# A change to a kernel

A Trainium2 kernel in raw Bass. Each change is traced through the code before it is run; then its result is given, and at the end why.

## The inputs

From the reference program:

~~~python
D_MODEL = 1024
BATCH = 1
SEQ = 512
DEPTH = 1
N_META = 16
EPS = 1e-6
NEG = -1e30
M_HEADS = 8
M_DQK = 64
M_DV = 128
M_CHUNK = 64
A_HEADS = 8
A_NOPE = 128
A_ROPE = 64
A_DV = 128
Q_LORA = 256
KV_LORA = 128
ROPE_THETA = 10000.0
Q_BLOCK = 128
N_EXPERTS = 32
TOP_K = 4
D_FF = 1024
SWIGLU_ALPHA = 1.702
SWIGLU_LIMIT = 7.0
MOE_BLOCK = 128
IN_SIZES = (M_HEADS * M_DQK, M_HEADS * M_DQK, M_HEADS * M_DV, M_HEADS * M_DV,
            2 * M_HEADS, 2 * M_HEADS, Q_LORA, KV_LORA, A_ROPE, 2 * D_MODEL)
D_IN = sum(IN_SIZES)
IN_OFFSETS = tuple(int(s) for s in np.cumsum(IN_SIZES)[:-1])
kernel_name = 'hybrid_mlstm_mla_moe_encoder'
_drawn_inputs = setup_inputs
def setup_inputs(seed: int = 0) -> dict:
    key = jax.random.key(seed)
    ks = jax.random.split(key, 22)
    f32 = jnp.float32
    def nrm(k, shape, scale):
        return jax.random.normal(k, shape, f32) * scale
    def gain(k, shape):
        return 1.0 + 0.02 * jax.random.normal(k, shape, f32)
    f_bias = jnp.linspace(3.0, 6.0, M_HEADS, dtype=f32)[None, None, :]
    return {
        'x': nrm(ks[0], (BATCH, SEQ, D_MODEL), 1.0),
        'meta_tokens': nrm(ks[1], (N_META, D_MODEL), 1.0),
        'norm_mix': gain(ks[2], (DEPTH, D_MODEL)),
        'w_in': nrm(ks[3], (DEPTH, D_MODEL, D_IN), D_MODEL ** -0.5),
        'm_b_i': nrm(ks[4], (DEPTH, 2, M_HEADS), 0.1),
        'm_b_f': f_bias + nrm(ks[5], (DEPTH, 2, M_HEADS), 0.1),
        'm_norm': gain(ks[6], (DEPTH, M_HEADS, M_DV)),
        'w_m_proj': nrm(ks[7], (DEPTH, M_HEADS * M_DV, D_MODEL), (M_HEADS * M_DV) ** -0.5),
        'a_w_uq': nrm(ks[8], (DEPTH, Q_LORA, A_HEADS, A_NOPE + A_ROPE), Q_LORA ** -0.5),
        'a_w_ukv': nrm(ks[9], (DEPTH, KV_LORA, A_HEADS, A_NOPE + A_DV), KV_LORA ** -0.5),
        'a_norm_q': gain(ks[10], (DEPTH, Q_LORA)),
        'a_norm_kv': gain(ks[11], (DEPTH, KV_LORA)),
        'w_a_proj': nrm(ks[12], (DEPTH, A_HEADS * A_DV, D_MODEL), (A_HEADS * A_DV) ** -0.5),
        'w_out': nrm(ks[13], (DEPTH, D_MODEL, D_MODEL), D_MODEL ** -0.5),
        'norm_ffn': gain(ks[14], (DEPTH, D_MODEL)),
        'w_router': nrm(ks[15], (DEPTH, D_MODEL, N_EXPERTS), D_MODEL ** -0.5),
        'b_router': nrm(ks[16], (DEPTH, N_EXPERTS), 0.01),
        'w1': nrm(ks[17], (DEPTH, N_EXPERTS, D_MODEL, 2 * D_FF), D_MODEL ** -0.5),
        'b1': nrm(ks[18], (DEPTH, N_EXPERTS, 2 * D_FF), 0.01),
        'w2': nrm(ks[19], (DEPTH, N_EXPERTS, D_FF, D_MODEL), D_FF ** -0.5),
        'b2': nrm(ks[20], (DEPTH, N_EXPERTS, D_MODEL), 0.01),
        'norm_final': gain(ks[21], (D_MODEL,)),
    }
def setup_inputs(seed=0):
    import zlib
    import numpy as np
    out = dict(_drawn_inputs(seed))
    spreads = {}
    factors = {'m_b_i': 22.425,
     'a_norm_q': 5.521,
     'a_norm_kv': 4.253,
     'b1': 21.918,
     'b2': 25.136,
     'norm_final': 7.527,
     'm_norm': 6.429,
     'norm_ffn': 2.782,
     'b_router': 3.472}
    for name, (base, spread) in spreads.items():
        noise = np.random.default_rng([zlib.crc32(name.encode()), seed]).standard_normal(out[name].shape)
        drawn = base * np.exp(spread * noise) if base else spread * noise
        out[name] = __import__('jax').numpy.asarray(drawn.astype(out[name].dtype))
    for name, factor in factors.items():
        out[name] = (out[name] * factor).astype(out[name].dtype)
    return out
~~~

## The kernel

This version passes the check below. Parts that the changes do not touch are left out, as marked.

~~~python
import numpy as np
from contextlib import ExitStack
import concourse.bass as bass
from concourse import mybir
F32 = mybir.dt.float32
BF16 = mybir.dt.bfloat16
I32 = mybir.dt.int32
ALU = mybir.AluOpType
ACT = mybir.ActivationFunctionType
AX = mybir.AxisListType
P = 128
D = 1024
KT = D // P
T = 512
META = 16
MT = T // P
TK = T + META
H = 8
PAIRS = H // 2
DQK, DV = 64, 128
NOPE, ROPE, ADV = 128, 64, 128
QL, KVL = 256, 128
E = 32
TOPK = 4
FF = 1024
BANK = 512
SLOT = 2048
SLOTS = 12
NEG = -1e30
EPS = 1e-6
C_Q, C_K, C_V, C_O = 0, 512, 1024, 2048
C_IF, C_CQ, C_CKV, C_KR, C_G = 3072, 3104, 3360, 3488, 3552
C_MISC = C_G - C_IF
CAP = 96
TT = CAP // 32
QR = D // 4
NQ = 18
MAXOVER = T * TOPK // (CAP + 1)
OVW = 24
SPARE = CAP
ROUND = 12582912.0
AT_H, AT_END = MT + 1, 2 * MT + 1
ACT_ML, DVE_ML, DVE_AT, DVE_MX = 24, 41, 27, 1
K_ID, K_ONE, K_MF, K_MB, K_US, K_IO, K_EPS, K_HALF, K_QTR, K_SEL, K_KNO, K_END = 0, 128, 256, 384, 512, 640, 672, 673, 674, 676, 708, 836
def constant_tables():
# ... lines 46 to 63 left out
    rope = np.stack([np.tile(cos, (4, 1)), np.concatenate([-sin, sin, -sin, sin])], 1)
    dim = np.arange(ROPE)
    row, other = 32 * (dim // 16) + H + dim % 16, (dim + half) % ROPE
    rope_k = np.zeros((P, 2, TK), np.float32)
    rope_k[row, 0] = cos[dim % half]
    rope_k[row, 1] = np.where(dim < half, 1, -1)[:, None].astype(np.float32) * sin[dim % half]
    perm = np.zeros((P, 2, P), np.float32)
    for h0 in (0, ROPE):
        perm[row, 0, h0 + dim] = 1
        perm[row, 1, h0 + other] = 1
    pair = np.zeros((P, MT, TOPK, 2), np.float32)
    pair[:, :, :, 0] = (np.arange(P)[:, None] + P * np.arange(MT)[None, :])[:, :, None]
    spare = np.zeros((32, NQ, E, 2), np.float32)
    spare[:, :, :, 0] = T + np.arange(32)[:, None, None] + 32 * (np.arange(NQ) % TT)[None, :, None]
    return {"c_table": c, "c_rope": np.ascontiguousarray(rope), "c_rope_k": rope_k, "c_perm": perm, "c_pair": pair.reshape(P, -1),
            "c_spare": spare.reshape(32, -1)}
class Steps:
    def __init__(self, eng, sem, start=0, per=None):
        self.eng, self.sem, self.start, self.per, self.n = eng, sem, start, per, 0
    def did(self, ins):
        ins.then_inc(self.sem, 1)
        self.n += 1
    def settle(self):
        self.eng.wait_ge(self.sem, self.start + self.n)
    def alone(self, ins):
        self.did(ins)
        self.settle()
    def end(self):
        assert self.per is None or self.per == self.n, (self.per, self.n)
        return self.n
def program(nc, x, meta, norm_mix, w_in, m_b_i, m_b_f, m_norm, w_m_proj, w_uq, w_ukv, a_norm_q,
            a_norm_kv, w_a_proj, w_out, norm_ffn, w_router, b_router, w1, b1, w2, b2, norm_final,
            c_table, c_rope, c_rope_k, c_perm, c_pair, c_spare, out):
    with ExitStack() as ctx:
        build(ctx, nc, x, meta, norm_mix, w_in, m_b_i, m_b_f, m_norm, w_m_proj, w_uq, w_ukv,
              a_norm_q, a_norm_kv, w_a_proj, w_out, norm_ffn, w_router, b_router, w1, b1, w2, b2,
              norm_final, c_table, c_rope, c_rope_k, c_perm, c_pair, c_spare, out)
def build(ctx, nc, x, meta, norm_mix, w_in, m_b_i, m_b_f, m_norm, w_m_proj, w_uq, w_ukv, a_norm_q,
          a_norm_kv, w_a_proj, w_out, norm_ffn, w_router, b_router, w1, b1, w2, b2, norm_final,
          c_table, c_rope, c_rope_k, c_perm, c_pair, c_spare, out):
    def sb(name, cols, dt=F32, rows=P):
        return ctx.enter_context(nc.sbuf_tensor(name, [rows, cols], dt))
    def sem(name):
        return ctx.enter_context(nc.semaphore(name))
    def dram(name, shape, dt):
        return nc.dram_tensor(name, shape, dt, kind="Internal").ap()
    def view(t, at, *dims):
        n = 1
        for d in dims:
            n *= d
        v = t[:, at:at + n]
        if len(dims) == 2:
            v = v.rearrange("p (a b) -> p a b", a=dims[0])
        elif len(dims) == 3:
            v = v.rearrange("p (a b c) -> p a b c", a=dims[0], b=dims[1])
        return v
# ... lines 120 to 122 left out
    before = ct[:, K_US:K_US + P]
# ... lines 124 to 127 left out
    xs = view(x_sb, 0, MT, D)
    ring = sb("ring", SLOTS * SLOT)
    uT_sb = sb("uT_sb", KT * TK)
# ... lines 131 to 143 left out
    def col(*dims):
        n = 1
        for d in dims:
            n *= d
        at_small[0] += n
        assert at_small[0] <= 1800, at_small
        return view(small, at_small[0] - n, *dims)
# ... lines 151 to 166 left out
    PS = ctx.enter_context(nc.psum_tensor("PS", [P, 8, BANK], F32))
# ... lines 168 to 170 left out
    x_tile_in = [sem(f"x_tile_in{m}") for m in range(MT + 1)]
# ... lines 172 to 177 left out
    KA = 280
    pe_misc = sem("pe_misc")
    CKV_DONE, IF_DONE, SUM_KV_DONE, CQ_DONE, KR_DONE, SUM_Q_DONE, GATES_TURNED = range(1, 8)
# ... lines 181 to 208 left out
    tab = view(tabs, 0, TT, E, 2)
# ... lines 210 to 217 left out
    gains_in, wr_in, b1f_in, b1_ready, b1_selected, xt_ready, xt_stored, pe_xt, xtT_ready, pe_lg = map(sem, (
        "gains_in", "wr_in", "b1f_in", "b1_ready", "b1_selected", "xt_ready", "xt_stored", "pe_xt", "xtT_ready", "pe_lg"))
    ex_in, ex_ready, sel_ready, pe_pos, pos_used, xtT0_ready, wrg_ready, rows_ready, table_ready, spare_in, placed, tab_in, idx4_ready = map(sem, (
        "ex_in", "ex_ready", "sel_ready", "pe_pos", "pos_used", "xtT0_ready", "wrg_ready", "rows_ready", "table_ready", "spare_in", "placed", "tab_in", "idx4_ready"))
    g_all_ready, pe_gT, gT_ready, pe_b2, b2_added, acc_in = map(sem, ("g_all_ready", "pe_gT", "gT_ready", "pe_b2", "b2_added", "acc_in"))
    chunk_in = [sem(f"chunk_in{c}") for c in range(SLOTS)]
    xg_in, y_out = [[sem(f"{name}{n}") for n in range(2)] for name in ("xg_in", "y_out")]
    idx_ready, pe_tx, xgT_ready, w1_used, w2_used, pe_hid, hid_used = map(sem, (
        "idx_ready", "pe_tx", "xgT_ready", "w1_used", "w2_used", "pe_hid", "hid_used"))
    g_ready, s_ready, act_ready, pe_ta, actT_ready, pe_y, y_ready = map(sem, (
        "g_ready", "s_ready", "act_ready", "pe_ta", "actT_ready", "pe_y", "y_ready"))
    tabo_in, idx_ov_ready = sem("tabo_in"), sem("idx_ov_ready")
    expert_steps = sem("expert_steps")
    out_ready, out_stored = sem("out_ready"), sem("out_stored")
    def slot(n):
        return n * SLOT
    HALF = TK // 2
    w_misc = view(hm_sb, 0, KT, C_MISC)
    w_if = view(ring, slot(3), KT, P)
    perm = view(ring, slot(3) + KT * P, 2, P)
    un = view(ring, slot(4), 2, D)
    junk = view(ring, slot(5), SLOT)
    meta_sb = view(ring, slot(6), D)
    root = view(ring, slot(7), SLOT)
    zif, g_tmp, lf_hi = (view(mix_sb, (2 + n) * TK, TK) for n in range(3))
    li_row, lf_row, b_row = (view(at_sb, n * TK, TK) for n in range(3))
# ... lines 244 to 248 left out
    ORDER = (0, 1, 2, MT, 3)
    wq_s, wk_s = view(ring, slot(0), KT, P), view(ring, slot(0) + KT * P, KT, P)
    wv_s, wo_s = view(ring, slot(1), KT, 2 * DV), view(ring, slot(2), KT, 2 * DV)
    DEC = 9 * T
    def dec_f(hh, j):
        return view(ring, slot(3) + hh * DEC + j * T, T)
    def dec_b(hh, j):
        return view(ring, slot(3) + hh * DEC + (5 + j) * T, T)
    def diagonal(hh, d):
        at = slot(3) + hh * DEC + d * 5 * T
        return view(ring, at, MT, T + P)[:, :, 0:P]
# ... lines 260 to 289 left out
    wap = w_a_proj.rearrange("(k p) n -> p k n", p=P)
    wop = w_out.rearrange("(k p) n -> p k n", p=P)
    w_r = view(w_r_sb, 0, KT, E)
    gain_f, gain_l = view(at_sb, 0, D), view(at_sb, D, D)
    xt = view(hm_sb, 0, MT, D)
    xtT = [view(uT_sb, n * D, KT, P) for n in range(2)]
    sq_junk = view(uT_sb, KT * T - D, D)
    rt = [view(at_sb, 2 * D + n * MT * E, MT, E) for n in range(16)]
    (lg, gt, eq, eqn, sel, ex, rank, qn_r, drow, tmp_r) = rt[:10]
    selk, prod, prod_g = (view(at_sb, 2 * D + n * MT * E, TOPK, E) for n in range(10, 13))
    ov_cmp, ov_tmp = view(uT_sb, 0, OVW, E), view(uT_sb, D, OVW, E)
    b2_sb = view(low_sb, 1024, D)
    xg = [view(mix_sb, n * TT * QR, TT, QR) for n in range(2)]
    xgT = [view(mix_sb, (2 + n) * TT * QR, KT, CAP) for n in range(2)]
    act_sb = view(mix_sb, 4 * TT * QR, TT, QR)
    actT = view(hm_sb, 0, KT, CAP)
    y_sb = [view(hm_sb, (1 + n) * TT * QR, TT, QR) for n in range(2)]
    s_sb, g_sb = view(hm_sb, 3 * TT * QR, TT, QR), view(hm_sb, 4 * TT * QR, TT, QR)
    l_sb = view(low_sb, 0, TT, QR)
    b1_f = view(low_sb, 0, 2 * FF)
    b1_by = b1_part.rearrange("p (c n) -> p c n", c=2)
    CHUNK_SLOT = [0, 1, 2, 3, 8, 9, 10, 11, 4, 5, 6, 7]
    w1_c = [view(ring, slot(CHUNK_SLOT[c]), 2, FF) for c in range(8)]
    w2_c = [view(ring, slot(CHUNK_SLOT[8 + c]), 2, D) for c in range(4)]
    w1v = w1.rearrange("e (k p) n -> p e k n", p=P)
    w2v = w2.rearrange("e (k p) n -> p e k n", p=P)
    def bank(b):
        return PS[:, b, :]
    def group(pe, out, pairs):
        for n, (w, r) in enumerate(pairs):
            last = nc.tensor.matmul(out, w, r, start=n == 0, stop=n == len(pairs) - 1)
        return last
    def halves(b):
        return PS[:, b:b + 2, 0:HALF]
    def in_two(t):
        return t.rearrange("p (a b) -> p a b", a=2)
    def passed(eng):
        eng.sem_inc(waits_passed, 1)
    def overflow(eng):
        eng.wait_ge(table_ready, 1)
        return eng.value_load(over_i[0:1, 2 * OVW:2 * OVW + 1], min_val=0, max_val=MAXOVER)
    block = ctx.enter_context(nc.Block())
    @block.sync
    def _(sp):
        def load_x(m):
            dst, src = (xs[:, m, :], x[m * P:(m + 1) * P, :]) if m < MT else (meta_sb[0:META, :], meta)
            sp.dma_start(dst, src).then_inc(x_tile_in[m], 16)
        load_x(0)
        sp.dma_start(ct[:, :], c_table).then_inc(const_in, 16)
        load_x(1)
        load_x(MT)
# ... lines 341 to 343 left out
        sp.dma_start(w_misc[:, :, 0:C_CKV - C_IF], win[:, :, C_IF:C_CKV]).then_inc(misc_in, 16)
        sp.dma_start(rope_k, c_rope_k).then_inc(rope_in, 16)
        sp.dma_start(perm, c_perm).then_inc(rope_in, 16)
        def load_ml(i, again):
            if again:
                sp.wait_ge(pe_k, i)
            sp.dma_start(wq_s, win[:, :, bass.ds(i * P + C_Q, P)]).then_inc(ml_w[0], 16)
            sp.dma_start(wk_s, win[:, :, bass.ds(i * P + C_K, P)]).then_inc(ml_w[0], 16)
            if again:
                sp.wait_ge(pe_v, i)
            sp.dma_start(wv_s, win[:, :, bass.ds(i * (2 * DV) + C_V, 2 * DV)]).then_inc(ml_w[1], 16)
            if again:
                sp.wait_ge(pe_o, i * 2)
            sp.dma_start(wo_s, win[:, :, bass.ds(i * (2 * DV) + C_O, 2 * DV)]).then_inc(ml_w[2], 16)
# ... lines 358 to 361 left out
        def load_at(i, again):
            if again:
                sp.wait_ge(pe_av2, i)
            for k in range(2):
                for c, w0, w in ((0, 0, NOPE), (2 * NOPE, NOPE, ROPE)):
                    sp.dma_start(w_q[:, k, c:c + 2 * w].rearrange("p (h n) -> p h n", h=2),
                                 wuq[:, k, bass.ds(i * 2, 2), w0:w0 + w]).then_inc(at_w, 16)
            sp.dma_start(w_kv, wukv[:, bass.ds(i * (2 * (NOPE + ADV)), 2 * (NOPE + ADV))]).then_inc(at_w, 16)
        def load_gates(par, n, src, at, j):
            sp.dma_start(w_f[par][n], src[:, :, bass.ds(j * P + at, P)]).then_inc(gx_w[2 * par + n], 16)
        load_at(0, False)
        sp.wait_ge(decay_ready, 2 * PAIRS)
        sp.dma_start(rope_q, c_rope[:, :, 0:T]).then_inc(rope_in, 16)
        sp.wait_ge(pe_pv, 2 * PAIRS)
        for par in range(2):
# ... lines 377 to 397 left out
        sp.wait_ge(mix_ready, 2 * KT + 1)
        sp.dma_start(gain_f, norm_ffn.partition_broadcast(P)).then_inc(gains_in, 16)
        sp.dma_start(gain_l, norm_final.partition_broadcast(P)).then_inc(gains_in, 16)
        def load_w1(k, e):
            sp.dma_start(w1_c[k].rearrange("p c n -> p (c n)"),
                         w1v[:, bass.ds(e, 1), k, :].rearrange("p e n -> p (e n)")).then_inc(chunk_in[k], 16)
        def load_w2(c, e):
            sp.dma_start(w2_c[c], w2v[:, bass.ds(e, 1), 2 * c:2 * c + 2, :].rearrange("p e k n -> p (e k) n")).then_inc(chunk_in[8 + c], 16)
        def load_up(i, e):
            for k in range(KT):
                if k < KT - 1:
                    sp.wait_ge(w1_used, i * (KT - 1) + (k + 2 - KT))
                else:
                    sp.wait_ge(pe_hid, i)
                load_w1(k, e)
        def load_down(i, e):
            for c in range(4):
                if c < 3:
                    sp.wait_ge(w2_used, i * 3 + (c - 2))
                else:
                    sp.wait_ge(pe_y, i)
                load_w2(c, e)
        for k in range(KT):
            load_w1(k, 0)
        def store_xt(m):
            sp.wait_ge(xt_ready, m + 1)
            sp.dma_start(xt_rows[m * P:(m + 1) * P, :], xt[:, m, :]).then_inc(xt_stored, 16)
        for m in range(MT - 1):
            store_xt(m)
        sp.wait_ge(pe_h, 2 * MT)
        for c in range(4):
            load_w2(c, 0)
        store_xt(MT - 1)
        sp.wait_ge(placed, 16 * MT * TOPK)
        for j in range(2):
            sp.dma_start(tab[32 * j:32 * j + 32].rearrange("p q e v -> p (q e v)"),
                         tab_by[:, 0:TT].rearrange("p q e v -> p (q e v)")).then_inc(tab_in, 16)
        load_up(1, 1)
        with sp.Fori(2, E) as i:
            load_up(i, i)
            load_down(i - 1, i - 1)
        load_down(E - 1, E - 1)
        over = overflow(sp)
        with sp.If(over > 0):
            with sp.Fori(0, over) as n:
                sp.wait_ge(y_out[0], n * 48 + 24 * E)
                expert = sp.value_load(over_i[0:1, bass.ds(n, 1)], min_val=0, max_val=E - 1)
                first = sp.value_load(over_i[0:1, bass.ds(n + OVW, 1)], min_val=0, max_val=NQ - TT)
                for j in range(4):
                    sp.dma_start(tab_ov[32 * j:32 * j + 32], tab_by[:, bass.ds(first, TT), bass.ds(expert, 1), :].rearrange("p q e v -> p q (e v)")).then_inc(tabo_in, 16)
                load_up(n + E, expert)
                load_down(n + E, expert)
        sp.wait_ge(y_out[0], over * 48 + 24 * E)
        sp.wait_ge(y_out[1], 24 * E)
        for m in range(MT):
            sp.dma_start(xs[:, m, :], acc_rows[m * P:(m + 1) * P, :]).then_inc(x_tile_in[m], 16)
        for m in range(MT):
            sp.wait_ge(out_ready, m + 1)
            sp.dma_start(out[m * P:(m + 1) * P, :], xt[:, m, :]).then_inc(out_stored, 16)
        sp.wait_ge(out_stored, 16 * MT)
    @block.gpsimd
    def _(pool):
        st = Steps(pool, pool_steps)
        with nc.allow_non_contiguous_dma(reason="small vectors turned to columns"):
            pool.dma_start(g_q, a_norm_q.rearrange("(k p) -> p k", p=P)).then_inc(small_in, 16)
            pool.dma_start(g_kv, a_norm_kv.rearrange("(k p) -> p k", p=P)).then_inc(small_in, 16)
# ... lines 464 to 484 left out
        for rows in (xt_rows, acc_rows):
            pool.dma_start(rows[T:T + SPARE, :], zeros[0:SPARE, :]).then_inc(spare_zeroed, 16)
        base = st.end()
        nc.gpsimd.memset(v_sb[:, 0:MT, :, DV:DV + 1], 1.0).then_inc(ones_ready, 1)
# ... lines 489 to 492 left out
        with pool.Fori(0, PAIRS) as i:
            st = Steps(pool, pool_steps, i * 2 + base, 2)
            for hh in range(2):
                for d in range(2):
                    src = m_dram[bass.ds(i * 2 + (32 * d + hh), 1), :]
                    pool.dma_start(m_bc[:, hh, d, :], src.partition_broadcast(P)).then_inc(ml_m, 16)
            for hh in range(2):
                pool.wait_ge(hss_ready, i * 2 + (hh + 1))
# ... lines 501 to 517 left out
        st = Steps(pool, pool_steps, base_p)
        pool.dma_start(pair.rearrange("p m k v -> p (m k v)"), c_pair).then_inc(wr_in, 16)
        pool.dma_start(w_r, w_router.rearrange("(k p) n -> p k n", p=P)).then_inc(wr_in, 16)
        pool.dma_start(b_r, b_router.partition_broadcast(P)).then_inc(wr_in, 16)
        with nc.allow_non_contiguous_dma(reason="a small vector turned to columns"):
            pool.dma_start(g_ffn, norm_ffn.rearrange("(k p) -> p k", p=P)).then_inc(wr_in, 16)
        pool.wait_ge(wr_in, 64)
        nc.gpsimd.tensor_tensor(w_r, w_r, g_ffn.unsqueeze(2).broadcast_to([P, KT, E]), ALU.mult).then_inc(wrg_ready, 1)
        pool.dma_start(tab_by.rearrange("p q e v -> p (q e v)"), c_spare).then_inc(spare_in, 16)
        pool.wait_ge(ao_ready, H + 1)
        pool.dma_start(b1_f[0:E, :], b1).then_inc(b1f_in, 16)
# ... lines 529 to 537 left out
        def root_h(m):
            pool.wait_ge(sumsq_x, AT_H + m + 1)
            st.alone(nc.gpsimd.tensor_scalar(rstd[:, m:m + 1], ss[:, m:m + 1], 1.0 / D, EPS, ALU.mult, ALU.add))
            nc.gpsimd.tensor_tensor(rstd[:, m:m + 1], rstd[:, m:m + 1], half_col, ALU.pow).then_inc(rstd_ready, 1)
        def place(m):
            pool.wait_ge(rows_ready, m + 1)
            for k in range(TOPK):
                n = m * TOPK + k
                pool.indirect_dma_start(out=tab_dram, out_offset=bass.IndirectOffsetOnAxis(ap=drow_i[:, n:n + 1], axis=0),
                                        in_=pair[:, m, k, :], in_offset=None).then_inc(placed, 16)
# ... lines 548 to 557 left out
        def gather(n, idx):
            for t in range(TT):
                pool.indirect_dma_start(out=xg[n][:, t, :], out_offset=None, in_=xt_dram,
                                        in_offset=bass.IndirectOffsetOnAxis(ap=idx[t], axis=0)).then_inc(xg_in[n], 16)
        def add_rows(n, idx):
            for t in range(TT):
                pool.indirect_dma_start(out=acc_dram, out_offset=bass.IndirectOffsetOnAxis(ap=idx[:, t:t + 1], axis=0),
                                        in_=y_sb[n][:, t, :], in_offset=None, compute_op=ALU.add).then_inc(y_out[n], 16)
        def gather_expert(n, e, at):
            pool.wait_ge(pe_tx, e * 2 - 2)
            passed(pool)
            nc.gpsimd.tensor_copy(idx_g[n].unsqueeze(2), idx4[:, :, bass.ds(e, 1)]).then_inc(idx_ready, 1)
            pool.wait_ge(idx_ready, at)
            passed(pool)
            gather(n, [idx_g[n][:, t:t + 1] for t in range(TT)])
        def add_expert(n, e, at, again=True):
            pool.wait_ge(y_ready, e + 2)
            if again:
                pool.wait_ge(y_out[1 - n], (e + n) * 24)
            passed(pool)
            nc.gpsimd.tensor_copy(idx_s[n].unsqueeze(2), idx4[:, :, bass.ds(e, 1)]).then_inc(idx_ready, 1)
            pool.wait_ge(idx_ready, at)
            passed(pool)
            add_rows(n, idx_s[n])
# ... lines 582 to 584 left out
            gather(e % 2, [idx4[:, t, e:e + 1] for t in range(TT)])
        for m in range(MT):
            pool.wait_ge(b2_added, 2 * m + 2)
            pool.dma_start(acc_rows[m * P:(m + 1) * P, :], xs[:, m, :]).then_inc(acc_in, 16)
        pool.wait_ge(acc_in, 16 * MT)
        for e in range(2):
            add_expert(e, e, 2 * e + 1, e > 0)
            gather_expert(e, e + 4, 2 * e + 2)
        with pool.Fori(1, E // 2 - 2) as i:
            for n in range(2):
                add_expert(n, i * 2 + n, i * 4 + (1 + 2 * n))
                gather_expert(n, i * 2 + (4 + n), i * 4 + (2 + 2 * n))
        for e in range(E - 4, E):
            add_expert(e % 2, e, e + E - 3)
        over = overflow(pool)
        with pool.If(over > 0):
            with pool.Fori(0, over) as n:
                pool.wait_ge(idx_ov_ready, n + 1)
                pool.wait_ge(y_out[0], n * 48 + 24 * E)
                pool.wait_ge(y_out[1], 24 * E)
                passed(pool)
                gather(0, [idx_ov[:, t:t + 1] for t in range(TT)])
                pool.wait_ge(y_ready, n + (E + 2))
                passed(pool)
                add_rows(0, idx_ov)
        for m in range(MT):
            pool.wait_ge(sumsq_x, AT_END + m + 1)
            st.alone(nc.gpsimd.tensor_scalar(rstd[:, m:m + 1], ss[:, m:m + 1], 1.0 / D, EPS, ALU.mult, ALU.add))
            nc.gpsimd.tensor_tensor(rstd[:, m:m + 1], rstd[:, m:m + 1], half_col, ALU.pow).then_inc(rstd_ready, 1)
    @block.scalar
    def _(act):
        st = Steps(act, act_steps)
        with nc.allow_non_contiguous_dma(reason="a small vector turned to columns"):
            act.dma_start(g_mix, norm_mix.rearrange("(k p) -> p k", p=P)).then_inc(gain_in, 16)
        for n, m in enumerate(ORDER):
            r = P if m < MT else META
            src = xs[:, m, :] if m < MT else meta_sb[0:META, :]
            act.wait_ge(x_tile_in[m], 16)
            act.wait_ge(sumsq_x, n)
            nc.scalar.activation(junk[0:r, 0:D], src, ACT.Square, accum_out=ss[0:r, m:m + 1]).then_inc(sumsq_x, 1)
# ... lines 625 to 684 left out
            def gate_exp(par):
                act.wait_ge(pe_g, i * 4 + (2 * par + 1))
                act.wait_ge(mix_ready, i * 2 + (par + 1))
                nc.scalar.activation(sg[:, par, :], bank(7), ACT.Exp, scale=-1.0).then_inc(gexp_ready, 1)
            def turned_p(m):
                for hh in range(2):
                    act.wait_ge(pe_pt, i * 8 + (2 * m + hh + 1))
                    nc.scalar.copy(prT[hh][:, 0:MT, m * P:(m + 1) * P], bank(4 + hh).rearrange("p (a b) -> p a b", a=MT)).then_inc(ptx_ready, 1)
# ... lines 693 to 712 left out
        def square(m):
            act.wait_ge(h_out, 2 * (m + 1))
            act.wait_ge(sumsq_x, AT_H + m)
            nc.scalar.activation(sq_junk, xs[:, m, :], ACT.Square, accum_out=ss[:, m:m + 1]).then_inc(sumsq_x, 1)
        def turned_h(m):
            act.wait_ge(pe_xt, 2 * m + 2)
            if m >= 2:
                act.wait_ge(pe_lg, m - 1)
            nc.scalar.copy(xtT[m % 2][:, 4:8, :], bank(5).rearrange("p (a b) -> p a b", a=4)).then_inc(xtT_ready, 1)
        def exp_gates(m):
            act.wait_ge(ex_in, m + 1)
            nc.scalar.activation(ex[:, m, :], ex[:, m, :], ACT.Exp).then_inc(ex_ready, 1)
        def turned_gates(m):
            act.wait_ge(pe_gT, m + 1)
            nc.scalar.copy(gT[0:E, m * P:(m + 1) * P], PS[0:E, 7, 0:P]).then_inc(gT_ready, 1)
# ... lines 728 to 742 left out
        def turned_x(e, n):
            for h in range(2):
                act.wait_ge(pe_tx, e * 2 + (h + 1))
                nc.scalar.copy(xgT[n].rearrange("p (j h) (t c) -> p h t j c", h=2, t=TT)[:, h],
                               bank(3 + h)[:, 0:TT * P].rearrange("p (t j c) -> p t j c", t=TT, j=4)).then_inc(xgT_ready, 1)
        def turned_act(e):
            for h in range(2):
                act.wait_ge(pe_ta, e * 2 + (h + 1))
                nc.scalar.copy(actT.rearrange("p (j h) (t c) -> p h t j c", h=2, t=TT)[:, h],
                               bank(6 + h)[:, 0:TT * P].rearrange("p (t j c) -> p t j c", t=TT, j=4)).then_inc(actT_ready, 1)
        def sigmoid(e):
            act.wait_ge(g_ready, e + 1)
            nc.scalar.activation(s_sb, g_sb, ACT.Sigmoid, scale=1.702).then_inc(s_ready, 1)
        def y_rows(e, n, stored):
            act.wait_ge(pe_y, e + 1)
            if stored is not None:
                act.wait_ge(y_out[n], stored)
            nc.scalar.copy(y_sb[n], PS[:, 3:3 + TT, 0:QR]).then_inc(y_ready, 1)
        def select(n, column):
            nc.scalar.copy(b1_sel[n][:, :], column.broadcast_to([P, 32])).then_inc(b1_selected, 1)
# ... lines 763 to 788 left out
        turned_act(E - 1)
        y_rows(E - 1, 1, 24 * E - 48)
        over = overflow(act)
        with act.If(over > 0):
            with act.Fori(0, over) as n:
                act.wait_ge(pe_hid, n + E)
                select(0, ct[:, bass.ds(act.value_load(over_i[0:1, bass.ds(n, 1)], min_val=0, max_val=E - 1) + K_SEL, 1)])
                turned_x(n + E, 0)
                sigmoid(n + E)
                turned_act(n + E)
                y_rows(n + E, 0, n * 48 + 24 * E)
        for m in range(MT):
            act.wait_ge(x_tile_in[m], 32)
            act.wait_ge(sumsq_x, AT_END + m)
            nc.scalar.activation(sq_junk, xs[:, m, :], ACT.Square, accum_out=ss[:, m:m + 1]).then_inc(sumsq_x, 1)
    @block.vector
    def _(dve):
        st = Steps(dve, dve_steps)
        def scale(i, hh):
            dve.wait_ge(hrs_ready, i * 2 + (hh + 1))
            r = hrs[:, hh, :].unsqueeze(2).broadcast_to([P, MT, DV])
            nc.vector.tensor_tensor(h_sb[:, hh], h_sb[:, hh], r, ALU.mult).then_inc(h_ready, 1)
        def gated(i, hh):
            dve.wait_ge(pe_t, i * 2 + (hh + 1))
            nc.vector.scalar_tensor_tensor(hmT[:, bass.ds(i * 2 + hh, 1), :], bank(5 + hh).unsqueeze(1), g_pair[:, hh:hh + 1],
                                           o_sb[:, hh:hh + 1, :], ALU.mult, ALU.mult).then_inc(t_used, 1)
        def turned(n, g):
            m = ORDER[n]
            c, w = (m * P, P) if m < MT else (T, META)
            src = bank(2 * (n % 2) + g)[:, 0:4 * w].rearrange("p (a b) -> p a b", a=4)
            gain = g_mix[:, 4 * g:4 * g + 4].unsqueeze(2).broadcast_to([P, 4, w])
            dve.wait_ge(pe_ut, 2 * n + g + 1)
            nc.vector.tensor_tensor(uT[:, 4 * g:4 * g + 4, c:c + w], src, gain, ALU.mult).then_inc(ut_ready, 1)
        for n, m in enumerate(ORDER):
            r = P if m < MT else META
            src = xs[:, m, :] if m < MT else meta_sb[0:META, :]
            dve.wait_ge(rstd_ready, n + 1)
            dve.wait_ge(x_tile_in[m], 16)
            if n >= 2:
                dve.wait_ge(pe_ut, 2 * (n - 1))
# ... lines 829 to 851 left out
        for row, src, p0 in ((li_row, zif, 0), (lf_row, lf_hi, 64)):
# ... lines 853 to 861 left out
        def natural(nat, row):
            st.did(nc.vector.tensor_copy(nat[0:32, :], row[0:32, :]))
            st.did(nc.vector.memset(nat[32:64, 0:META], 0.0))
            st.did(nc.vector.tensor_copy(nat[32:64, META:TK], row[32:64, 0:T][:, ::-1]))
# ... lines 866 to 936 left out
            def output_gate(hh):
                dve.wait_ge(oexp_ready, i * 2 + (hh + 1))
                st.alone(nc.vector.tensor_scalar(o_sb[:, hh, :], o_sb[:, hh, :], 1.0, None, ALU.add))
                nc.vector.reciprocal(o_sb[:, hh, :], o_sb[:, hh, :]).then_inc(o_used, 1)
# ... lines 941 to 983 left out
            def gate_root(par, c0, c1):
                if c0 == 0:
                    dve.wait_ge(gexp_ready, i * 2 + (par + 1))
                    st.alone(nc.vector.tensor_scalar(sg[:, par, :], sg[:, par, :], 1.0, None, ALU.add))
                st.did(nc.vector.reciprocal(sg[:, par, c0:c1], sg[:, par, c0:c1]))
            def gate_mix(par):
                dve.wait_ge(pe_g, i * 4 + (2 * par + 2))
                st.settle()
                nc.vector.tensor_tensor(mixT[:, bass.ds(i * 2 + par, 1), :], bank(7).unsqueeze(1), sg[:, par:par + 1, :], ALU.mult).then_inc(mix_ready, 1)
# ... lines 993 to 1030 left out
        V = nc.vector
        def add_h(m, c):
            dve.wait_ge(pe_h, 2 * m + c + 1)
            xo = xs[:, m, c * BANK:(c + 1) * BANK]
            V.tensor_tensor(xo, xo, bank(2 * (m % 2) + c), ALU.add).then_inc(h_out, 1)
        def turned_h(m):
            dve.wait_ge(pe_xt, 2 * m + 1)
            V.tensor_copy(xtT[m % 2][:, 0:4, :], bank(4).rearrange("p (a b) -> p a b", a=4)).then_inc(xtT0_ready, 1)
        def normed(m):
            dve.wait_ge(rstd_ready, AT_H + m + 1)
            dve.wait_ge(gains_in, 32)
            V.scalar_tensor_tensor(xt[:, m, :], xs[:, m, :], rstd[:, m:m + 1], gain_f, ALU.mult, ALU.mult).then_inc(xt_ready, 1)
        def choose(m):
            dve.wait_ge(rstd_ready, AT_H + m + 1)
# ... lines 1045 to 1070 left out
        def slots_of(m):
            dve.wait_ge(pe_pos, m + 1)
            pos, q = PS[:, 6, E:2 * E], qn_r[:, m, :]
            st.alone(V.tensor_scalar(q, pos, 1.0 / 32, -15.5 / 32, ALU.mult, ALU.add))
            st.alone(V.tensor_scalar(q, q, ROUND, -ROUND, ALU.add, ALU.add))
            st.alone(V.scalar_tensor_tensor(drow[:, m, :], q, float(E - 32 * NQ * E), expert_no, ALU.mult, ALU.add))
            V.scalar_tensor_tensor(drow[:, m, :], pos, float(NQ * E), drow[:, m, :], ALU.mult, ALU.add).then_inc(pos_used, 1)
            dve.wait_ge(pos_used, m + 1)
            st.alone(V.tensor_tensor(prod, selk, drow[:, m, :].unsqueeze(1).broadcast_to([P, TOPK, E]), ALU.mult))
            st.alone(V.tensor_reduce(drow_f[:, m, :], prod, AX.X, ALU.add))
            V.tensor_copy(drow_by[:, m, :], drow_f[:, m, :]).then_inc(rows_ready, 1)
        def add_b2(m, c):
            dve.wait_ge(pe_b2, 2 * m + c + 1)
            xo = xs[:, m, c * BANK:(c + 1) * BANK]
            V.tensor_tensor(xo, xo, bank(7), ALU.add).then_inc(b2_added, 1)
        st.did(V.memset(tmp_r, 0.0))
        dve.wait_ge(wr_in, 80)
# ... lines 1088 to 1103 left out
        last = MT - 1
# ... lines 1105 to 1114 left out
        dve.wait_ge(tab_in, 64)
        V.tensor_scalar(idx4, tab[:, :, :, 0], 4.0, ct[:, K_QTR:K_QTR + 1], ALU.mult, ALU.add).then_inc(idx4_ready, 1)
        st.alone(V.tensor_scalar(n_over, cnt, 1.0 / CAP, -(1.0 + (CAP - 1) / 2) / CAP, ALU.mult, ALU.add))
        st.alone(V.tensor_scalar(n_over, n_over, ROUND, -ROUND, ALU.add, ALU.add))
# ... lines 1119 to 1130 left out
        st.settle()
        V.tensor_copy(over_i[:, 2 * OVW:2 * OVW + 1], cum_over[:, E - 1:E]).then_inc(table_ready, 1)
        def activate(e, gates):
            st = Steps(dve, expert_steps, e)
            dve.wait_ge(pe_hid, e + 1)
            V.tensor_scalar(g_sb, PS[:, 0:TT, 0:QR], 7.0, None, ALU.min).then_inc(g_ready, 1)
            V.tensor_scalar(l_sb, PS[:, 0:TT, QR:2 * QR], -7.0, 7.0, ALU.max, ALU.min).then_inc(hid_used, 1)
            dve.wait_ge(hid_used, e + 1)
            dve.wait_ge(g_ready, e + 1)
            st.alone(V.scalar_tensor_tensor(l_sb, l_sb, 1.0, g_sb, ALU.add, ALU.mult))
            dve.wait_ge(s_ready, e + 1)
            for t in range(TT):
                V.scalar_tensor_tensor(act_sb[:, t, :], l_sb[:, t, :], gates(t), s_sb[:, t, :], ALU.mult, ALU.mult).then_inc(act_ready, 1)
            dve.wait_ge(act_ready, e * TT + TT)
        activate(0, lambda t: tab[:, t, 0, 1:2])
        with dve.Fori(1, E) as i:
            activate(i, lambda t: tab[:, t, bass.ds(i, 1), 1])
        over = overflow(dve)
        with dve.If(over > 0):
            with dve.Fori(0, over) as n:
                dve.wait_ge(tabo_in, n * 64 + 64)
                V.tensor_scalar(idx_ov, tab_ov[:, :, 0], 4.0, ct[:, K_QTR:K_QTR + 1], ALU.mult, ALU.add).then_inc(idx_ov_ready, 1)
                activate(n + E, lambda t: tab_ov[:, t, 1:2])
        for m in range(MT):
            dve.wait_ge(rstd_ready, AT_END + m + 1)
            V.scalar_tensor_tensor(xt[:, m, :], xs[:, m, :], rstd[:, m:m + 1], gain_l, ALU.mult, ALU.mult).then_inc(out_ready, 1)
    @block.tensor
    def _(pe):
        pe.wait_ge(const_in, 16)
        def turn_u(n):
            r = P if ORDER[n] < MT else META
            pe.wait_ge(un_ready, n + 1)
            for g in range(2):
                if n >= 2:
                    pe.wait_ge(ut_ready, 2 * (n - 2) + g + 1)
                for k in range(4):
                    last = nc.tensor.transpose(bank(2 * (n % 2) + g)[:, k * r:(k + 1) * r], un[0:r, n % 2, (4 * g + k) * P:(4 * g + k + 1) * P], ident[0:r, 0:r])
                last.then_inc(pe_ut, 1)
        def with_u(out, w, c0=0, c1=T):
            return group(pe, out, [(w[:, k], uT[:, k, c0:c1]) for k in range(KT)])
        def up_to(out, w, c0, c1, ks):
            for k in ks:
                last = nc.tensor.matmul(out, w[:, k], uT[:, k, c0:c1], start=k == 0, stop=k == KT - 1)
            return last
# ... lines 1175 to 1202 left out
        def sum_cq():
            pe.wait_ge(sq_ready, 3)
            group(pe, bank(3), [(ones, junk[:, TK + n * T:TK + (n + 1) * T]) for n in range(2)]).then_inc(pe_misc, 1)
        def turn_gates():
            pe.wait_ge(root_ready, 2)
            pe.wait_ge(gates_ready, 2)
            for m in range(MT):
                nc.tensor.transpose(PS[:, 3, m * 40:(m + 1) * 40], a_nat[0:40, META + m * P:META + (m + 1) * P], ident[0:40, 0:40])
                nc.tensor.transpose(PS[:, 3, 200 + m * 40:200 + (m + 1) * 40], em_nat[0:40, META + m * P:META + (m + 1) * P], ident[0:40, 0:40])
            nc.tensor.transpose(PS[:, 3, MT * 40:(MT + 1) * 40], a_rep[0:40, :], ident[0:40, 0:40]).then_inc(pe_misc, 1)
        def turn_h(i):
            pe.wait_ge(pv_used, i * 2 + 2)
            for hh in range(2):
                pe.wait_ge(h_ready, i * 2 + (hh + 1))
                for m in range(MT):
                    last = nc.tensor.transpose(PS[:, 5 + hh, m * P:(m + 1) * P], h_sb[:, hh, m, :], ident)
                last.then_inc(pe_t, 1)
        def scores(i, j):
            if j == MT:
                passed(pe)
            for hh in range(2):
                h0 = DQK * hh
                nc.tensor.matmul(bank(2 * (j % 3) + hh), kT[h0:h0 + DQK, j * P:(j + 1) * P], qT[h0:h0 + DQK, :], start=True, stop=True).then_inc(pe_s, 1)
        def ml_pair(i, before):
            pe.wait_ge(ml_w[0], i * 32 + 32)
# ... lines 1228 to 1288 left out
        def att_start(i):
            pe.wait_ge(at_w, i * 80 + 80)
            pe.wait_ge(ao_ready, i * 2 + 1)
            for hh in range(2):
                last = group(pe, bank(hh), [(w_q[:, k, hh * NOPE:(hh + 1) * NOPE], cqT[:, k, :]) for k in range(2)])
            last.then_inc(pe_aq, 1)
            group(pe, bank(2), [(w_q[:, k, 2 * NOPE:2 * (NOPE + ROPE)], cqT[:, k, :]) for k in range(2)])
            pe.wait_ge(swap_ready, i * 4 + 4)
            group(pe, bank(3), [(w_swap[:, k], cqT[:, k, :]) for k in range(2)]).then_inc(pe_aq, 1)
        def fill(i, par, n, k0, k1):
            if k0 == 0:
                pe.wait_ge(gx_w[2 * par + n], i * 16 + 16)
                if n == 0:
                    pe.wait_ge(mix_ready, i * 2 + (par + 1))
                else:
                    pe.wait_ge(gexp_ready, i * 2 + (par + 1))
            src = (uT[:, :, 0:T], hmT)[n]
            for k in range(k0, k1):
                last = nc.tensor.matmul(bank(7), w_f[par][n][:, k], src[:, k, :], start=k == 0, stop=k == KT - 1)
            if k1 == KT:
                last.then_inc(pe_g, 1)
# ... lines 1310 to 1327 left out
            def turn_p(m):
                pe.wait_ge(p_ready, i * 8 + (2 * m + 2))
                if m >= 1:
                    pe.wait_ge(ptx_ready, i * 8 + 2 * m)
                pair = pr[:, 2 * (m % 2):2 * (m % 2) + 2, :].rearrange("p a b -> p (a b)")
                for hh in range(2):
                    for j in range(MT):
                        at = hh * (TK + META) + j * P
                        last = nc.tensor.transpose(PS[:, 4 + hh, j * P:(j + 1) * P], pair[:, at:at + P], ident)
                    if hh == 1:
                        last = nc.tensor.transpose(PS[0:2 * META, 6, m * P:(m + 1) * P], pair[:, T:TK + META], ident)
                    last.then_inc(pe_pt, 1)
# ... lines 1340 to 1382 left out
        def project(m, c, half):
            if half == 0 and m >= 2:
                pe.wait_ge(h_out, 2 * (m - 2) + c + 1)
            for k in range(4 * half, 4 * half + 4):
                last = nc.tensor.matmul(bank(2 * (m % 2) + c), mixT[:, k, m * P:(m + 1) * P], w_o[:, k, c * BANK:(c + 1) * BANK], start=k == 0, stop=k == KT - 1)
            if half == 1:
                last.then_inc(pe_h, 1)
        def turn_h(m):
            pe.wait_ge(h_out, 2 * m + 2)
            for g in range(2):
                for k in range(4):
                    last = nc.tensor.transpose(PS[:, 4 + g, k * P:(k + 1) * P], xs[:, m, (4 * g + k) * P:(4 * g + k + 1) * P], ident)
                last.then_inc(pe_xt, 1)
        def logits(m):
            if m:
                pe.wait_ge(pos_used, m)
            pe.wait_ge(xtT0_ready, m + 1)
            pe.wait_ge(xtT_ready, m + 1)
            group(pe, PS[:, 6, 0:E], [(xtT[m % 2][:, k, :], w_r[:, k, :]) for k in range(KT)]).then_inc(pe_lg, 1)
        def positions(m):
            pe.wait_ge(sel_ready, m + 1)
            if m == MT - 1:
                group(pe, PS[:, 6, 2 * E:3 * E], [(ones, sel[:, n, :]) for n in range(MT)])
            group(pe, PS[:, 6, E:2 * E], [(ones, sel[:, n, :]) for n in range(m)] + [(before, sel[:, m, :])]).then_inc(pe_pos, 1)
        def turn_gates(m):
            pe.wait_ge(g_all_ready, m + 1)
            if m:
                pe.wait_ge(b2_added, 2 * m)
            nc.tensor.transpose(PS[0:E, 7, 0:P], ex[:, m, :], ident).then_inc(pe_gT, 1)
        def bias2(m, c):
            pe.wait_ge(gT_ready, m + 1)
            if c:
                pe.wait_ge(b2_added, 2 * m + 1)
            nc.tensor.matmul(bank(7), gT[0:E, m * P:(m + 1) * P], b2_sb[0:E, c * BANK:(c + 1) * BANK], start=True, stop=True).then_inc(pe_b2, 1)
        pe.wait_ge(wr_in, 80)
        pe.wait_ge(wrg_ready, 1)
# ... lines 1419 to 1435 left out
        last = MT - 1
# ... lines 1437 to 1445 left out
        def turn_x(e, n, gathers):
            pe.wait_ge(xg_in[n], gathers)
            for h in range(2):
                for t in range(TT):
                    last = nc.tensor.transpose(PS[:, 3 + h, t * P:(t + 1) * P], xg[n][:, t, h * P:(h + 1) * P], ident)
                last.then_inc(pe_tx, 1)
        def turn_act(e):
            pe.wait_ge(act_ready, e * TT + TT)
            for h in range(2):
                for t in range(TT):
                    last = nc.tensor.transpose(PS[:, 6 + h, t * P:(t + 1) * P], act_sb[:, t, h * P:(h + 1) * P], ident)
                last.then_inc(pe_ta, 1)
        def up_start(e, n):
            pe.wait_ge(xgT_ready, e * 2 + 2)
            pe.wait_ge(b1_selected, e + 1)
            passed(pe)
            for t in range(TT):
                for j in range(4):
                    nc.tensor.matmul(PS[32 * j:32 * j + 32, t, :].rearrange("p (c n) -> p c n", c=2), b1_sel[n][:, :],
                                     b1_by[:, :, j * QR:(j + 1) * QR], start=True, stop=False)
        def up(e, n, k):
            pe.wait_ge(chunk_in[k], e * 16 + 16)
            for t in range(TT):
                for j in range(4):
                    last = nc.tensor.matmul(PS[32 * j:32 * j + 32, t, :].rearrange("p (c n) -> p c n", c=2), xgT[n][:, k, 32 * t:32 * t + 32],
                                            w1_c[k][:, :, j * QR:(j + 1) * QR], start=False, stop=k == KT - 1)
            last.then_inc(pe_hid if k == KT - 1 else w1_used, 1)
        def down(e):
            pe.wait_ge(actT_ready, e * 2 + 2)
            pe.wait_ge(y_ready, e + 1)
            for k in range(KT):
                if k % 2 == 0:
                    pe.wait_ge(chunk_in[8 + k // 2], e * 16 + 16)
                for t in range(TT):
                    for j in range(4):
                        last = nc.tensor.matmul(PS[32 * j:32 * j + 32, 3 + t, 0:QR], actT[:, k, 32 * t:32 * t + 32],
                                                w2_c[k // 2][:, k % 2, j * QR:(j + 1) * QR], start=k == 0, stop=k == KT - 1)
                if k % 2 == 1:
                    last.then_inc(pe_y if k == KT - 1 else w2_used, 1)
        TURN = 4
        def step(e, n, gathers):
            pe.wait_ge(hid_used, e)
            up_start(e, n)
            for k in range(KT):
                if k == TURN:
                    turn_act(e - 1)
                    if gathers is not None:
                        pe.wait_ge(y_ready, e)
                        turn_x(e + 1, 1 - n, gathers)
                up(e, n, k)
# ... lines 1496 to 1514 left out
        down(E - 1)
        over = overflow(pe)
        with pe.If(over > 0):
            with pe.Fori(0, over) as n:
                pe.wait_ge(y_ready, n + (E + 1))
                pe.wait_ge(hid_used, n + E)
                turn_x(n + E, 0, n * 48 + (24 * E + 48))
                up_start(n + E, 0)
                for k in range(KT):
                    up(n + E, 0, k)
                turn_act(n + E)
                down(n + E)
_CORE = ["norm_mix", "w_in", "m_b_i", "m_b_f", "m_norm", "w_m_proj", "a_w_uq", "a_w_ukv", "a_norm_q",
         "a_norm_kv", "w_a_proj", "w_out", "norm_ffn", "w_router", "b_router", "w1", "b1", "w2", "b2"]
def kernel(**inputs):
    import concourse.bacc as bacc
    from concourse.bass_utils import run_bass_kernel_spmd
    nc = bacc.Bacc("TRN2", target_bir_lowering=False, num_devices=1)
    arrays = {"x": np.ascontiguousarray(inputs["x"])[0], "meta_tokens": np.ascontiguousarray(inputs["meta_tokens"])}
    for name in _CORE:
        arrays[name] = np.ascontiguousarray(inputs[name])[0]
    arrays["norm_final"] = np.ascontiguousarray(inputs["norm_final"])
    arrays.update(constant_tables())
    args = [nc.dram_tensor(f"in_{n}", a.shape, mybir.dt.from_np(a.dtype), kind="ExternalInput").ap() for n, a in arrays.items()]
    out = nc.dram_tensor("out_dram", (T, D), F32, kind="ExternalOutput").ap()
    program(nc, *args, out)
    r = run_bass_kernel_spmd(nc, [{f"in_{n}": a for n, a in arrays.items()}], core_ids=[0])
    return r.results[0]["out_dram"].reshape(1, T, D)
~~~

## The check

Each version is built for the chip and then run in the instruction-level simulator with its race detector on. The run must end, and the outputs must be finite and agree with the reference within bounds. A version can fail by a data race, a semaphore race, a deadlock, NaN or inf, wrong values, a read of memory that it has not written, or a refusal by the build. The simulator fills memory that was never written with NaN and refuses most reads of bytes that still belong to an earlier tile.

## Change 1, to the kernel above

~~~diff
--- before.py
+++ after.py
@@ -76,7 +76,8 @@
     spare = np.zeros((32, NQ, E, 2), np.float32)
     spare[:, :, :, 0] = T + np.arange(32)[:, None, None] + 32 * (np.arange(NQ) % TT)[None, :, None]
     return {"c_table": c, "c_rope": np.ascontiguousarray(rope), "c_rope_k": rope_k, "c_perm": perm, "c_pair": pair.reshape(P, -1),
-            "c_spare": spare.reshape(32, -1)}
+            "c_spare": spare.reshape(32, -1),
+            "c_token": np.arange(T, dtype=np.float32)}
 class Steps:
     def __init__(self, eng, sem, start=0, per=None):
         self.eng, self.sem, self.start, self.per, self.n = eng, sem, start, per, 0
@@ -93,14 +94,14 @@
         return self.n
 def program(nc, x, meta, norm_mix, w_in, m_b_i, m_b_f, m_norm, w_m_proj, w_uq, w_ukv, a_norm_q,
             a_norm_kv, w_a_proj, w_out, norm_ffn, w_router, b_router, w1, b1, w2, b2, norm_final,
-            c_table, c_rope, c_rope_k, c_perm, c_pair, c_spare, out):
+            c_table, c_rope, c_rope_k, c_perm, c_pair, c_spare, c_token, out):
     with ExitStack() as ctx:
         build(ctx, nc, x, meta, norm_mix, w_in, m_b_i, m_b_f, m_norm, w_m_proj, w_uq, w_ukv,
               a_norm_q, a_norm_kv, w_a_proj, w_out, norm_ffn, w_router, b_router, w1, b1, w2, b2,
-              norm_final, c_table, c_rope, c_rope_k, c_perm, c_pair, c_spare, out)
+              norm_final, c_table, c_rope, c_rope_k, c_perm, c_pair, c_spare, c_token, out)
 def build(ctx, nc, x, meta, norm_mix, w_in, m_b_i, m_b_f, m_norm, w_m_proj, w_uq, w_ukv, a_norm_q,
           a_norm_kv, w_a_proj, w_out, norm_ffn, w_router, b_router, w1, b1, w2, b2, norm_final,
-          c_table, c_rope, c_rope_k, c_perm, c_pair, c_spare, out):
+          c_table, c_rope, c_rope_k, c_perm, c_pair, c_spare, c_token, out):
     def sb(name, cols, dt=F32, rows=P):
         return ctx.enter_context(nc.sbuf_tensor(name, [rows, cols], dt))
     def sem(name):
@@ -228,6 +229,7 @@
         "g_ready", "s_ready", "act_ready", "pe_ta", "actT_ready", "pe_y", "y_ready"))
     tabo_in, idx_ov_ready = sem("tabo_in"), sem("idx_ov_ready")
     expert_steps = sem("expert_steps")
+    token_in, mine_ready, pe_last, last_added = map(sem, ("token_in", "mine_ready", "pe_last", "last_added"))
     out_ready, out_stored = sem("out_ready"), sem("out_stored")
     def slot(n):
         return n * SLOT
@@ -299,6 +301,7 @@
     selk, prod, prod_g = (view(at_sb, 2 * D + n * MT * E, TOPK, E) for n in range(10, 13))
     ov_cmp, ov_tmp = view(uT_sb, 0, OVW, E), view(uT_sb, D, OVW, E)
     b2_sb = view(low_sb, 1024, D)
+    token_no, mine = view(uT_sb, 0, T), view(uT_sb, T, TT, T)
     xg = [view(mix_sb, n * TT * QR, TT, QR) for n in range(2)]
     xgT = [view(mix_sb, (2 + n) * TT * QR, KT, CAP) for n in range(2)]
     act_sb = view(mix_sb, 4 * TT * QR, TT, QR)
@@ -432,6 +435,8 @@
         for j in range(2):
             sp.dma_start(tab[32 * j:32 * j + 32].rearrange("p q e v -> p (q e v)"),
                          tab_by[:, 0:TT].rearrange("p q e v -> p (q e v)")).then_inc(tab_in, 16)
+        sp.wait_ge(table_ready, 1)
+        sp.dma_start(token_no, c_token.partition_broadcast(P)).then_inc(token_in, 16)
         load_up(1, 1)
         with sp.Fori(2, E) as i:
             load_up(i, i)
@@ -448,7 +453,7 @@
                 load_up(n + E, expert)
                 load_down(n + E, expert)
         sp.wait_ge(y_out[0], over * 48 + 24 * E)
-        sp.wait_ge(y_out[1], 24 * E)
+        sp.wait_ge(y_out[1], 24 * E - 48)
         for m in range(MT):
             sp.dma_start(xs[:, m, :], acc_rows[m * P:(m + 1) * P, :]).then_inc(x_tile_in[m], 16)
         for m in range(MT):
@@ -594,14 +599,14 @@
             for n in range(2):
                 add_expert(n, i * 2 + n, i * 4 + (1 + 2 * n))
                 gather_expert(n, i * 2 + (4 + n), i * 4 + (2 + 2 * n))
-        for e in range(E - 4, E):
+        for e in range(E - 4, E - 1):
             add_expert(e % 2, e, e + E - 3)
         over = overflow(pool)
         with pool.If(over > 0):
             with pool.Fori(0, over) as n:
                 pool.wait_ge(idx_ov_ready, n + 1)
                 pool.wait_ge(y_out[0], n * 48 + 24 * E)
-                pool.wait_ge(y_out[1], 24 * E)
+                pool.wait_ge(y_out[1], 24 * E - 48)
                 passed(pool)
                 gather(0, [idx_ov[:, t:t + 1] for t in range(TT)])
                 pool.wait_ge(y_ready, n + (E + 2))
@@ -798,7 +803,7 @@
                 turned_act(n + E)
                 y_rows(n + E, 0, n * 48 + 24 * E)
         for m in range(MT):
-            act.wait_ge(x_tile_in[m], 32)
+            act.wait_ge(last_added, m + 1)
             act.wait_ge(sumsq_x, AT_END + m)
             nc.scalar.activation(sq_junk, xs[:, m, :], ACT.Square, accum_out=ss[:, m:m + 1]).then_inc(sumsq_x, 1)
     @block.vector
@@ -1145,13 +1150,23 @@
         activate(0, lambda t: tab[:, t, 0, 1:2])
         with dve.Fori(1, E) as i:
             activate(i, lambda t: tab[:, t, bass.ds(i, 1), 1])
+        dve.wait_ge(token_in, 16)
+        for t in range(TT):
+            V.tensor_scalar(mine[:, t, :], token_no, tab[:, t, E - 1, 0:1], None, ALU.is_equal).then_inc(mine_ready, 1)
         over = overflow(dve)
         with dve.If(over > 0):
             with dve.Fori(0, over) as n:
                 dve.wait_ge(tabo_in, n * 64 + 64)
                 V.tensor_scalar(idx_ov, tab_ov[:, :, 0], 4.0, ct[:, K_QTR:K_QTR + 1], ALU.mult, ALU.add).then_inc(idx_ov_ready, 1)
                 activate(n + E, lambda t: tab_ov[:, t, 1:2])
+        def add_last(m):
+            dve.wait_ge(x_tile_in[m], 32)
+            dve.wait_ge(pe_last, m + 1)
+            V.tensor_tensor(xs[:, m, :], xs[:, m, :], PS[:, 2 * m:2 * m + 2, :].rearrange("p a b -> p (a b)"), ALU.add).then_inc(last_added, 1)
+        add_last(0)
         for m in range(MT):
+            if m < MT - 1:
+                add_last(m + 1)
             dve.wait_ge(rstd_ready, AT_END + m + 1)
             V.scalar_tensor_tensor(xt[:, m, :], xs[:, m, :], rstd[:, m:m + 1], gain_l, ALU.mult, ALU.mult).then_inc(out_ready, 1)
     @block.tensor
@@ -1524,6 +1539,16 @@
                     up(n + E, 0, k)
                 turn_act(n + E)
                 down(n + E)
+        pe.wait_ge(mine_ready, TT)
+        pe.wait_ge(y_ready, over + (E + 1))
+        passed(pe)
+        for m in range(MT):
+            for t in range(TT):
+                for j in range(4):
+                    r = slice(32 * j, 32 * j + 32)
+                    last = nc.tensor.matmul(PS[:, 2 * m + j // 2, (j % 2) * QR:(j % 2 + 1) * QR], mine[r, t, m * P:(m + 1) * P], y_sb[1][r, t, :],
+                                            start=t == 0, stop=t == TT - 1)
+            last.then_inc(pe_last, 1)
 _CORE = ["norm_mix", "w_in", "m_b_i", "m_b_f", "m_norm", "w_m_proj", "a_w_uq", "a_w_ukv", "a_norm_q",
          "a_norm_kv", "w_a_proj", "w_out", "norm_ffn", "w_router", "b_router", "w1", "b1", "w2", "b2"]
 def kernel(**inputs):
~~~

### Trace

1. The diff by hunk.
- `constant_tables` adds `c_token`, 512 floats 0..511; signatures pass it on.
- Semaphores `token_in, mine_ready, pe_last, last_added` are added.
- `token_no` = `uT_sb` columns 0..511; `mine` = columns 512..2047, shape [128, 3, 512].
- sync: wait `table_ready` 1, load `token_no`; the final `y_out[1]` wait drops from 24E to 24E-48.
- gpsimd: `add_expert` for e = 31 goes; the overflow wait drops to 24E-48.
- scalar: the final squares wait on `last_added`.
- vector: three `is_equal` ops write `mine`; `add_last(m)` adds PSUM banks 2m, 2m+1 into `xs`.
- tensor: 4·3·4 = 48 matmuls with K = 32, M = 128, N = 256 go into all eight banks.

2. Does the new data overwrite something live in `uT_sb`? `uT_sb` has 8·528 = 4224 columns. `ov_cmp` takes 0..767, `ov_tmp` 1024..1791, and `sq_junk` 3072..4095. The overflow tables are finished by vector before `V.tensor_copy(over_i[...]).then_inc(table_ready, 1)`, which follows `st.settle()`. The load waits on `table_ready`. `xtT` was read by the logits, which come before the positions and the tables. `mine` is written by vector itself, much later, and `sq_junk` lies apart from it. The region is free.

3. Are the selector values right? `tab[32j + s, t, e, 0]` holds the token number of slot 32t+s, repeated for j = 0..3 under `tab_in` 64. Unused slots carry T + ..., at least 512, so they match none of 0..511. `mine[32j+s, t, token]` is 1 for the token in that slot. The [P,1] scalar operand and the SBUF output are legal. `y_sb[1][32j+s, t, :]` is quarter j of that slot's row, since `down` writes `PS[32*j:32*j+32, 3+t, 0:QR]` from weight columns `j*QR:(j+1)*QR`. Quarter j belongs at column j·256, that is bank 2m + j//2, offset (j%2)·256. The intended mapping is correct.

4. Counts. Without expert 31, `y_out[1]` receives 15·48 = 720 = 24·32 - 48, which meets both new waits. `y_out[0]` still gets 16·48 = 768 plus 48 per overflow. `add_expert(1 - n)` waits before that keep their values. For e = 30 the index count is e + E - 3 = 59, as before. These agree, so no wait is starved.

5. Are the banks free when tensor begins the new loop? It waits `y_ready, over + (E + 1)`. `add_expert` needs e+2 for expert e, so expert 31 brings the count to 33 = E+1, and each overflow adds one. Scalar's copy of banks 3..5 is that increment's producer; its copies of banks 6 and 7 precede it in its FIFO; vector's reads of banks 0..2 led to `hid_used`, `g_ready`, then `act_ready`, then the down product. All eight banks are drained. `y_sb[1]` is not touched by the overflow, which uses `y_rows(n + E, 0, ...)`. `mine_ready` 3 covers the three masks.

6. Could the tail deadlock? Vector does `add_last(0)`, `add_last(1)`, then waits `rstd_ready` for tile 0; scalar's square of tile 0 needs `last_added` 1, already given, and gpsimd follows `sumsq_x`. For m = 1 and 2 the next add precedes the wait, and for m = 3 none is left. `add_last(m)` needs `x_tile_in[m]` 32, from a load that needs no new output. The new sync wait on `table_ready` needs `tab_in`, and sync's table loads were issued before it. The chain moves. Scalar's read of `xs` follows the load through `last_added`.

7. Is the accumulation over t sound inside a shared bank? Take m = 0. The loop is t outer, j inner, with `start=t == 0`.
- t=0, j=0: start, bank 0. Clears bank 0's bits in all four quadrants (M = 128), writes columns 0..255 and sets their bits.
- t=0, j=1: start, also bank 0 (j//2 = 0), columns 256..511. The Trainium skill's PSUM page states that a first matmul's flag clears bits over the whole 2 KiB bank in the quadrants written. Bits of columns 0..255 become clear; their data remains.
- t=0, j=2 and j=3: the same in bank 1.
- t=1, j=0: no start, bits of columns 0..255 clear, so it overwrites. The t=0 sum is gone.
- t=1, j=1: bits 256..511 are set, so it adds correctly.
- t=2, j=0: bits set again, adds.
So quarters 0 and 2 hold only t=1 plus t=2, and quarters 1 and 3 hold all three. Bank pairs 2m, 2m+1 for m = 1, 2, 3 repeat this.

8. Does the loss matter numerically? Slots 0..31 of expert 31 are its first tokens in order; with about 64 tokens expected per expert (512·4/32), that group is full. About 32 rows lose a quarter-0 and quarter-2 contribution, 512 of 1024 columns each, of one of four chosen experts. What was added is finite: the overwrite of a one-hot product gives zeros for those tokens. The later norm does not restore it. `up_start` and `up` avoid this case: there each start matmul spans the whole 512-column bank for its own quadrant.

9. Can the two writers of one bank collide? j=0 uses array rows 0..31 and j=1 rows 32..63, issued back to back into bank 2m at all four quadrants. The TensorE and PSUM pages of the Trainium skill say different row tiles may run concurrently and must not write one bank × quadrant together. Nothing separates them here. In `scores` the row halves go to different banks, `2 * (j % 3) + hh`. This is a second, timing-dependent fault on the chip; their columns are disjoint, so no byte overlaps.

10. Remaining place: vector's `add_last(m)` reads banks 2m, 2m+1 while tensor may fill 2m+2 onward. These are different banks, and `pe_last` m+1 closes it.

11. Weighing. The cleared bits in step 7 happen on every schedule, and on a chip, by the PSUM page, leave finite wrong sums in half the columns of about 32 tokens. The row-tile overlap of step 9 is possible rather than certain to be reported. Wrong values are the forecast, with a PSUM bank conflict as the alternative.

Verdict before the run: it gives wrong values (chance of passing: 4 in 100).

### Result

The version failed with a data race.

~~~text
PsumBankConflict: PSUM bank conflict (core 0): PE WRITE(PS) and the earlier PE WRITE(PS) both use PSUM bank 0, partitions 0-31, and nothing orders them: the earlier instruction is PE instruction #8396 and engine PE is only synchronized with PE instructions through #8395. PSUM collision: two Tensor Engine matmuls from different row tiles (stationary operands at SBUF partitions 0 and 32, tiling mode 32x128) write the same PSUM bank quadrant (partitions 0-127 and 0-127) without ordering. The PE array runs different row tiles of one tiling mode concurrently; on trn2 this is NRT error 1004 (PSUM_COLLISION) at 4 or more fp32 columns per matmul and silently wrong sums at 1-2 columns.
Prior Instruction I-5209 :  PE Matmult out=[dt.float32@PS_set:[[4096, 128], [1, 256]]] in=[dt.float32@hm_sb_set+1536:[[4096, 32], [1, 256]], dt.float32@uT_sb_set+512:[[4224, 32], [1, 128]]] start_tensor_calc=True stop_tensor_calc=False tile_size=(32, 128) tile_position=(0, 0) 
Current Instruction I-5210 :  PE Matmult out=[dt.float32@PS_set+256:[[4096, 128], [1, 256]]] in=[dt.float32@hm_sb_set+132608:[[4096, 32], [1, 256]], dt.float32@uT_sb_set+135680:[[4224, 32], [1, 128]]] start_tensor_calc=True stop_tensor_calc=False tile_size=(32, 128) tile_position=(32, 0) 
~~~

## Trying a fix

Step 9 found this fault. I-5209 is its j = 0 matmul at m = 0, t = 0, `tile_position=(0, 0)`. I-5210 is j = 1, `tile_position=(32, 0)`, offset 256. Both write bank 0; PE is synchronized only through #8395, before #8396.

~~~diff
--- before.py
+++ after.py
@@ -1162,6 +1162,7 @@
         def add_last(m):
             dve.wait_ge(x_tile_in[m], 32)
-            dve.wait_ge(pe_last, m + 1)
-            V.tensor_tensor(xs[:, m, :], xs[:, m, :], PS[:, 2 * m:2 * m + 2, :].rearrange("p a b -> p (a b)"), ALU.add).then_inc(last_added, 1)
+            dve.wait_ge(pe_last, m + 2 - m % 2)
+            xo, b = xs[:, m, :].rearrange("p (a b) -> p a b", a=4), 4 * (m // 2)
+            V.tensor_tensor(xo, xo, PS[:, b:b + 4, (m % 2) * QR:(m % 2 + 1) * QR], ALU.add).then_inc(last_added, 1)
         add_last(0)
         for m in range(MT):
@@ -1547,5 +1548,5 @@
                 for j in range(4):
                     r = slice(32 * j, 32 * j + 32)
-                    last = nc.tensor.matmul(PS[:, 2 * m + j // 2, (j % 2) * QR:(j % 2 + 1) * QR], mine[r, t, m * P:(m + 1) * P], y_sb[1][r, t, :],
+                    last = nc.tensor.matmul(PS[:, 4 * (m // 2) + j, (m % 2) * QR:(m % 2 + 1) * QR], mine[r, t, m * P:(m + 1) * P], y_sb[1][r, t, :],
                                             start=t == 0, stop=t == TT - 1)
             last.then_inc(pe_last, 1)
~~~

Row tile j alone writes banks j and 4 + j, and each bank finishes one token group before the next start, which also cures step 7. Vector waits for both groups of a bank; its wait for 4 before `add_last(2)` also keeps `xt[:, 1, :]` from overwriting `y_sb[1]` while tensor reads it. Tensor needs nothing from those adds, so no deadlock arises. The four-bank view and unseen tail counts are the remaining risk. Chance of passing: 88 in 100.

The patched version passed the check.

The run confirms the two hunks together; neither was tested alone, and the patched version was not run on a chip. The patch cures the fault, since no bank now has two row tiles. It gives up the overlap of the adds for m = 0 and 2 with the tensor groups for m = 1 and 3. The `xt[:, 1, :]` hazard named in the forecast follows from the code, but no run showed it. No other printed place needs mending.

## Why change 1 failed

The rule that decides the case is in the message and in the Trainium skill's PSUM page: two row tiles of one tiling mode may not write one bank × quadrant together, even at disjoint columns. Queue order does not separate them. Before the change, the operands of `up` and `down` spanned all 128 partitions, so those matmuls had no separate row tiles, and `scores` gave its row halves different banks.

A chip would be harmed: the PSUM page reports the error for such writes at four or more fp32 columns, measured on trn2, and here there are 256. This kernel was not run on one.

The trace in hindsight. Step 9 found the reported pair but called it "timing-dependent" and closed on "so no byte overlaps"; step 11 then ranked it "possible rather than certain to be reported". Two things went unchecked. Disjoint columns do not help, because the rule goes by bank × quadrant. The detector judges missing order, and the printed loop has no wait between j=0 and j=1, so the report was certain. It also comes first: the pair is complete at t=0, while the loss in step 7 needs the t=1 write.

Step 7's second fault is real by the PSUM page, but that outcome was not run. The patched version lacks it: within one m each bank holds one open group, and the odd m starts its group in the same bank only after the even m's stop.

Step 10 looked at banks alone. In the failing version `add_last(2)` waits for `pe_last` 3, and vector may then write `xt[:, 1, :]`, columns 1024..2047 of `hm_sb`, while tensor's m = 3 matmuls still read `y_sb[1]`, columns 1536..2303. The patched wait for 4 orders the two.

The counts in steps 4 and 6 hold.

To carry over. When a change adds matmuls that contract over fewer than 128 partitions and whose operands start at different partitions, list the bank and quadrants each row tile writes; two row tiles of one tiling mode that write one bank × quadrant with no wait or explicit drain between them to order them conflict, whatever their columns.
